# A change to a kernel

A Trainium2 kernel in raw Bass. Each change is traced through the code before it is run; then its result is given, and at the end why.

## The inputs

From the reference program:

~~~python
D_MODEL = 1024
BATCH = 1
SEQ = 256
DEPTH = 1
PLE_DIM = 256
DIFF_HEADS = 4
DIFF_HEAD_DIM = 64
DIFF_WIDTH = DIFF_HEADS * 2 * DIFF_HEAD_DIM
MOBA_HEADS = 8
MOBA_HEAD_DIM = 64
MOBA_WIDTH = MOBA_HEADS * MOBA_HEAD_DIM
MOBA_BLOCK = 256
MOBA_TOPK = 3
ROT_DIM = 16
ROPE_THETA = 500000.0
Q_CHUNK = 128
N_BRANCHES = 2
IN_COLS = 4 * DIFF_WIDTH + 4 * MOBA_WIDTH + N_BRANCHES * D_MODEL
EPS = 1e-6
SUBLN_EPS = 1e-5
D_MIX = D_MODEL
HEAD_DIM = 64
NSA_HEADS = 8
NSA_KV_HEADS = 2
NSA_WIDTH = NSA_HEADS * HEAD_DIM
KV_W = NSA_KV_HEADS * HEAD_DIM
CONV_GROUPS = 8
CONV_WIDTH = D_MIX - NSA_WIDTH
CONV_K = 3
CMP_BLK = 32
CMP_STRIDE = 16
SEL_BLK = 64
SEL_TOPN = 8
WINDOW = 512
Q_BLK = 64
FORCE_SCORE = 1e4
REL_BUCKETS = 32
REL_MAX_DIST = 128
PEER_HEADS = 8
PEER_NKEYS = 128
PEER_EXPERTS = PEER_NKEYS * PEER_NKEYS
PEER_QDIM = 128
PEER_TOPK = 16
PEER_CHUNK = 128
IN_COLS_2 = sum(IN_SIZES)
SPLIT_POINTS = tuple(int(v) for v in np.cumsum(IN_SIZES)[:-1])
def setup_inputs(seed=0):
    out = dict(first_inputs(seed))
    for name, value in second_inputs(seed + 1).items():
        if name != "x":
            out[name + "_2"] = value
    return out
def setup_inputs(seed=0):
    import zlib
    import numpy as np
    out = dict(_drawn_inputs(seed))
    spreads = {}
    factors = {'norm_g': 4.678,
     'lambda_k1': 6.171,
     'lambda_q2': 6.301,
     'lambda_k2': 2.765,
     'subln_g': 8.0,
     'ln_ffn_g_2': 4.019,
     'cmp_pe_k_2': 8.0,
     'cmp_pe_v_2': 3.416,
     'norm_attn_g_2': 4.507,
     'norm_conv_g_2': 4.831}
    for name, (base, spread) in spreads.items():
        noise = np.random.default_rng([zlib.crc32(name.encode()), seed]).standard_normal(out[name].shape)
        drawn = base * np.exp(spread * noise) if base else spread * noise
        out[name] = __import__('jax').numpy.asarray(drawn.astype(out[name].dtype))
    for name, factor in factors.items():
        out[name] = (out[name] * factor).astype(out[name].dtype)
    return out
~~~

## The kernel

This version passes the check below. Parts that the changes do not touch are left out, as marked.

~~~python
from contextlib import ExitStack
import numpy as np
import concourse.bass as bass
from concourse import mybir
F32 = mybir.dt.float32
F32R = mybir.dt.float32r
BF16 = mybir.dt.bfloat16
U32 = mybir.dt.uint32
ALU = mybir.AluOpType
ACT = mybir.ActivationFunctionType
AX = mybir.AxisListType.X
P = 128
T = 256
TT = T // P
D = 1024
KC = D // P
DH = 64
HEADS = 8
HALF = HEADS // 2
NKEYS = 128
TOPK = 16
NEG = -1e30
LOWEST = -3.0e38
LAM_INIT = 0.8 - 0.6 * float(np.exp(-0.3 * 0))
# ... lines 25 to 33 stand in the diff
CMP_N, CMP_PAD = (T - 32) // 16 + 1, 32
RING = 4
HSLOT = D // 2
TRI = P + T
V_MODS = 4
MODS_A, MODS_O, MODS_B, MODS_C = 23, 26, 34, 40
# ... lines 40 to 46 left out
ROWS = {"dv": (4, 512, T), "mv": (4, 512, T), "nv": (2, T, T)}
# ... lines 48 to 109 left out
SLOT_AT = {}
for _n, (_s, _i) in enumerate(SLOTS):
    SLOT_AT.setdefault(_s, _n)
SPLIT = {_n: _k for _k, _n in enumerate(n for n, (s, _) in enumerate(SLOTS) if s[0] not in ("ple", "cmpk", "cmpv"))}
NSPLIT = len(SPLIT)
# ... lines 115 to 120 stand in the diff
GRP = 16
GROUPS = P // GRP
LATE = (P - POOL_TILES) // GRP
PAR = {}
_at = 0
# ... lines 126 to 138 left out
def block_program(nc, x_t, p_t, params, consts, weights, c_rows, mods, w2k, w2v, pe, keys, u_t, v_rows, final_rows,
                  bias_one, c_dram, bias_dram, g_dram, out_t):
    with ExitStack() as ctx:
        def sb(name, shape, dt=F32):
            return ctx.enter_context(nc.sbuf_tensor(name, shape, dt))
        def sem(name):
            return ctx.enter_context(nc.semaphore(name))
        psum = ctx.enter_context(nc.psum_tensor("psum", [P, 8, 512], F32))
        arena = sb("arena", [P, P, T])
        ring = sb("ring", [P, RING, D])
# ... lines 149 to 156 stand in the diff
        iota = sb("iota", [P, P])
        ones = sb("ones", [P, P])
        valid = sb("valid", [P, TT])
        mod = sb("mod", [P, 48])
        gm = sb("gm", [P, 2, KC])
        std = sb("std", [P, T])
        rstd = sb("rstd", [P, T])
        small = sb("small", [P, 64])
        nmax = sb("nmax", [P, 2, 4])
        sums = sb("sums", [P, 2, 4])
        rsum = sb("rsum", [P, 2, 4])
        gsig = sb("gsig", [P, TT, 24])
        cst1 = sb("cst1", [P, 3, 16])
        top_v = sb("top_v", [P, 2, HEADS, TOPK])
        gsum = sb("gsum", [P, 3, TT * HEADS])
        eps_c = sb("eps_c", [P, 3])
        def pcol(name, a=0, n=1):
            return par[:, PAR[name][0] + a:PAR[name][0] + a + n]
        def blk(a, n=1):
            return arena[:, a, :] if n == 1 else arena[:, a:a + n, :]
        def flat(a, n):
            return arena[:, a:a + n, :].rearrange("p a b -> p (a b)")
        QK, RAW, DV, MV, SIL, SIG, OT = 0, 16, 32, 36, 40, 48, 64
        SC, PT, EX, SQ, MERGED, PLE, PTOK, TAB, MSK, REL = 72, 78, 88, 94, 102, 110, 118, 120, 122, 124
# ... lines 181 to 188 left out
        top_i = blk(105).bitcast(U32).rearrange("p (m h k) -> p m h k", m=2, h=HEADS)
# ... lines 190 to 192 left out
        best_i = blk(109)[:, 0:P].bitcast(U32).rearrange("p (h k) -> p h k", h=HEADS)
# ... lines 194 to 271 left out
        a_read = sem("a_read")
# ... lines 273 to 279 left out
        hi_done = sem("hi_done")
        lo0_done = sem("lo0_done")
        lo1_done = sem("lo1_done")
        lo2_done = sem("lo2_done")
        half_used = sem("half_used")
# ... lines 285 to 327 left out
        key_done = sem("key_done")
        key_read = sem("key_read")
        topk_step = sem("topk_step")
        picked = sem("picked")
# ... lines 332 to 337 stand in the diff
        wgt_ready = sem("wgt_ready")
        hot2_ready = sem("hot2_ready")
        wgt2_ready = sem("wgt2_ready")
        early_weighted = sem("early_weighted")
        route_done = sem("route_done")
        g_read = sem("g_read")
# ... lines 344 to 392 left out
        AT = {s: n for n, s in enumerate(a_order)}
        rope_blocks = [n for n in FIRST1 if n[1] in "qk" and n[0] in "dm"]
        VT = {s: n for n, s in enumerate(v_order)}
        NA, NVB = len(a_order), len(v_order)
# ... lines 397 to 422 left out
        def mod_at(m):
            if m >= MODS_C:
                return flat(120, 4), 4
            first, at = [x for x in ((0, MERGED), (MODS_A, RAW), (MODS_O, SIG + 8), (MODS_B, MERGED)) if x[0] <= m][-1]
# ... lines 427 to 480 left out
        def _(sp):
# ... lines 482 to 525 left out
            with sp.Fori(spill_from // RING, (spill_from + QUADS) // RING) as it:
                for s in range(RING):
                    n = it * RING + s
                    load_tile(u_t, NSLOT, s, n, ((lo1_done, NSPLIT + n - RING + 1),))
                    if s % 2:
                        sp.wait_ge(g_read, n - spill_from + 1)
                        at = (it * 2 + s // 2 - spill_from // 2) * (8 * GRP)
# ... lines 533 to 550 left out
        def _(pe_):
# ... lines 552 to 565 left out
            def mm(out, lhs, rhs, start, stop, **kw):
                return nc.tensor.matmul(out, lhs, rhs, start=start, stop=stop, **kw)
# ... lines 568 to 614 left out
            def split_projection(n, k, ready, take=take_a, done=a_done):
                out = take(n)
                for b in range(2):
                    half = half_ready(k, b)
# ... lines 619 to 644 left out
            for s in STEPS:
# ... lines 646 to 667 left out
                elif kind == "proj" and s[1] in ROWS:
                    jobs, width, cols = ROWS[s[1]]
                    k0, slots = SPLIT[SLOT_AT[s]], SLOTS_OF.get(s[1], 1)
                    take, at, done = (take_v, VT, v_done) if jobs == 4 else (take_a, AT, a_done)
# ... lines 672 to 674 left out
                    for x in range(2 * slots):
                        half = half_ready(k0 + x // 2, x % 2)
                        for j in range(jobs):
# ... lines 678 to 683 left out
                            for y in range(each):
# ... lines 685 to 687 left out
                                o, end = out[j][:, 0:cols], c == KC - 1
# ... lines 689 to 747 left out
                elif kind == "pv":
# ... lines 749 to 758 left out
                    elif p < 8:
                        v = flat(MV, 4).rearrange("p (i n) -> p i n", i=TT)
                        for i in range(TT):
                            for m in range(2):
                                o, at = out[DH * m:DH * m + DH, P * i:T], P * (p - 4) + DH * m
                                last = mm(o, v[:, i, at:at + DH], pt[:, m, T * i:T + P * i], i == 0, i == 1)
                    else:
# ... lines 766 to 769 left out
                        for w, pp in ((0, pt_of(p - 1)), (1, pt)):
                            for i in range(TT):
                                for m in range(2):
                                    o, at = out[DH * m:DH * m + DH, P * i:T], P * w + DH * m
                                    last = mm(o, v[:, i, at:at + DH], pp[:, m, T * i:T + P * i], False, w == 1 and i == 1)
                    last.then_inc(a_done, 1)
                elif kind == "subln":
                    for j in range(2):
                        pe_.wait_ge(osq_done, 2 * j + 2)
                        take_a(AT[s + (j,)])
                        mm(psum[:, AT[s + (j,)] % 2, :], ones[:, :], flat(SQ + 2 * j, 2), True, True).then_inc(a_done, 1)
# ... lines 781 to 785 left out
                elif kind == "merge":
                    pe_.wait_ge(max_done, 32)
                    for nb in range(KC):
                        k = SPLIT[SLOT_AT[s]] + nb
                        for ab in range(2):
                            n = VT[s + (2 * nb + ab,)]
                            out = take_v(n)
                            half = half_ready(k, ab)
# ... lines 794 to 806 left out
                elif kind == "cmpk":
                    pe_.wait_ge(a_read, filled("proj", "vc"))
# ... lines 809 to 818 left out
                elif kind in ("cmpk1", "cmpv1"):
                    s = (kind[:4],)
                    which = 0 if kind == "cmpk1" else 1
                    pe_.wait_ge(a_read, filled(*s, 0))
# ... lines 823 to 832 left out
                elif kind == "cmps":
                    pe_.wait_ge(a_read, filled("cmpk", 1))
# ... lines 835 to 837 left out
                    for i in range(TT):
                        for r in range(4):
                            for g in range(2):
                                at = (i * 4 + r) * CMP_PAD
# ... lines 842 to 862 left out
                elif kind == "route":
                    pe_.wait_ge(peer_in, 16)
                    pe_.wait_ge(v_read, NVB)
                    for x in range(4):
                        i, first = x // 2, 4 * (x % 2)
                        if x >= 2:
                            pe_.wait_ge(key_read, x - 1)
                        for j in range(4):
                            for m in range(2):
                                hd = first + j
                                pe_.wait_ge(a_read, filled("wq", hd))
                                last = mm(psum[:, 2 + 2 * (x % 2) + m, j * P:j * P + P],
# ... lines 875 to 884 stand in the diff
                    if b:
                        pe_.wait_ge(lo1_done, NSPLIT + n + 1)
                    else:
                        pe_.wait_ge(lo2_done, n + 1)
                    for c4 in range(4):
# ... lines 890 to 928 stand in the diff
                pe_.wait_ge(act_lo, n + 1)
                for b in range(2):
                    pe_.wait_ge(hi_done, 2 * (NSPLIT + P + n) + b + 1)
                    if b:
                        pe_.wait_ge(lo1_done, NSPLIT + P + n + 1)
                    else:
                        pe_.wait_ge(lo0_done, NSPLIT + n + 1)
                    w1, w0 = (w[:, (2 * k + b) % 4, :] for w in (w_hi, w_lo))
                    for i in range(TT):
                        out, t = y_bank(i, b), slice(P * i, P * i + P)
                        mm(out, h_hi[:, s % 4, t], w1, first, False)
                        mm(out, h_lo[:, s % 4, t], w1, False, False)
                        last = mm(out, h_hi[:, s % 4, t], w0, False, final)
                    last.then_inc(y_done if b else half_used, 1)
            def turn_residual():
                pe_.wait_ge(act_read, P)
                for k in range(4):
                    for c in range(4):
                        nb, t = 4 * (k % 2) + c, slice(P * (k // 2), P * (k // 2) + P)
                        last = nc.tensor.transpose(psum[:, XBANKS[k], c * P:c * P + P], xres[:, nb, t], ident[:, :])
# ... lines 949 to 969 left out
            for i in range(TT):
                for n in (P - 2, P - 1):
# ... lines 972 to 975 left out
                    for b in range(2):
                        if i == 0:
                            pe_.wait_ge(hi_done, 2 * (NSPLIT + P + n) + b + 1)
                            pe_.wait_ge(*((lo0_done, NSPLIT + n + 1), (lo1_done, NSPLIT + P + n + 1))[b])
# ... lines 980 to 986 left out
        def _(act):
            def empty(n, dst, func=ACT.Copy, cols=None, **kw):
                act.wait_ge(a_done, n + 1)
                src = abuf(n) if cols is None else abuf(n)[:, 0:cols]
                nc.scalar.activation(dst, src, func, **kw).then_inc(a_read, 1)
# ... lines 992 to 1003 left out
            def high(half, src):
                nc.scalar.activation(w_hi[:, half, :], src, ACT.Copy).then_inc(hi_done, 1)
            def high_slot(k, b, n):
                i, value = slot_of(n)
                act.wait_ge(slot_in[i], value)
                if k >= 2:
# ... lines 1010 to 1017 stand in the diff
                    elif b:
                        act.wait_ge(act_done, n - 1)
                    else:
                        act.wait_ge(half_used, NHALF + n - 1)
                    at = b * HSLOT
                    high((2 * (NSPLIT + s) + b) % 4, ring[:, (NSLOT + s) % RING, at:at + HSLOT])
            def high_parts(kind, chunks):
                for c in chunks:
                    src, made, free = part_of(kind, c)
                    act.wait_ge(*made)
                    act.wait_ge(*free)
                    nc.scalar.activation(h_hi[:, c, :], src, ACT.Copy).then_inc(part_hi, 1)
# ... lines 1030 to 1046 left out
            for s in STEPS:
# ... lines 1048 to 1072 left out
                elif kind == "norm":
# ... lines 1074 to 1096 left out
                    first = {0: 0, 2: 8, 3: 16}[k]
                    for c in range(KC):
                        act.wait_ge(t_ready, first + c + 1)
# ... lines 1100 to 1102 left out
                        if k:
                            sh = (0 if k == 2 else 24) + c
                            nc.scalar.activation(h_hi[:, c, :], t, ACT.Identity, bias=mod[:, sh:sh + 1]).then_inc(th_done, 1)
                        else:
                            nc.scalar.activation(h_hi[:, c, :], t, ACT.Copy).then_inc(th_done, 1)
# ... lines 1108 to 1151 left out
                elif kind == "turn":
# ... lines 1153 to 1159 left out
                    nc.scalar.activation(pt_of(p)[:, 0:m, :], turned[:, 0:m, :], ACT.Copy).then_inc(pt_done, 1)
                elif kind == "pv":
# ... lines 1162 to 1165 left out
                    if p < 4:
                        act.wait_ge(a_read, filled("pv", p))
                        act.wait_ge(a_done, filled("norm", 0, "ssq"))
                        square(blk(OT + p), blk(SQ + p), osq_done)
                    if p > 8:
                        act.wait_ge(a_read, filled("pv", p))
                        act.wait_ge(x1_ssq, 1)
                        square(blk(OT + 4 + (p - 9) // 2), blk(SQ + 4 + (p - 9) // 2), osq_done)
                elif kind == "subln":
                    for j in range(2):
                        n = AT[s + (j,)]
                        act.wait_ge(a_done, n + 1)
                        nc.scalar.activation(flat(SQ + 2 * j, 2), psum[:, n % 2, :], ACT.Sqrt, scale=1.0 / P,
                                             bias=eps_c[:, 1:2]).then_inc(a_read, 1)
# ... lines 1180 to 1190 left out
                elif kind in ("cmpk", "cmpv"):
# ... lines 1192 to 1195 left out
                    nc.scalar.activation(pebias[which], hid[:, 2, 0:1], ACT.Copy).then_inc(cmp_bias, 1)
                    act.wait_ge(cmp_bias, which + 1)
                    act.wait_ge(zero_set, 1)
                    nc.scalar.activation(h1[which][:, :, 0:CMP_N], hid[:, 0:2, :], ACT.Gelu_apprx_tanh, bias=pebias[which]).then_inc(a_read, 1)
                elif kind in ("cmpk1", "cmpv1"):
# ... lines 1201 to 1203 left out
                    else:
# ... lines 1205 to 1210 left out
                        last.then_inc(a_read, 1)
                elif kind == "cmpt":
                    act.wait_ge(cmp_step, 2)
                    nc.scalar.activation(cpt, turned[:, :, 0:T], ACT.Copy).then_inc(pt_done, 1)
# ... lines 1215 to 1229 left out
                elif kind == "route":
                    for n in range(2):
                        high_u(n, n, True)
                    for x in range(4):
                        i, first = x // 2, 4 * (x % 2)
                        act.wait_ge(key_done, x + 1)
                        banks = psum[:, 2 + 2 * (x % 2):4 + 2 * (x % 2), :]
                        nc.scalar.activation(scores_of(i)[:, :, first:first + 4, :],
                                             banks.rearrange("p m (j k) -> p m j k", j=4), ACT.Copy)\
                            .then_inc(key_read, 1)
            def gelu(s, n):
# ... lines 1241 to 1260 stand in the diff
                for t in range(4):
                    col = sel_w2[:, 4 * q + t:4 * q + t + 1] if isinstance(q, int) else sel_w2[:, bass.ds(q * 4 + t, 1)]
                    last = nc.scalar.activation(wgt[2][:, s % 2, t, :], hot2[:, s % 2, t, :], ACT.Copy, scale=col)
# ... lines 1264 to 1270 stand in the diff
                    act.wait_ge(spilled[s // 2], 16 * more)
                act.wait_ge(early_weighted, q + 1)
                dst = stage[:, s // 2, :, 4 * (s % 2):4 * (s % 2) + 4, :].rearrange("p r t g -> p t r g")
                nc.scalar.activation(dst, late_of(psum[:, GBANKS[s], :]), ACT.Copy).then_inc(g_read, 1)
            first = POOL_TILES + COPY_LAG
            for s in range(4):
                high_u(s, first + s, False)
                gelu(s + 2, first + s - 2)
                third_weights(s, COPY_LAG + s)
                copy_quad(s, s, None)
            with act.Fori(first // 4 + 1, (POOL_TILES + QUADS) // 4) as it:
                for s in range(4):
                    high_u(s, it * 4 + s, False)
                    gelu(s + 2, it * 4 + s - 2)
                    third_weights(s, it * 4 + s - POOL_TILES)
                    copy_quad(s, it * 4 + s - first, it - first // 4)
# ... lines 1287 to 1297 stand in the diff
                    if first:
                        act.wait_ge(*((half_used, NHALF + P + n - 1), (act_done, P + n - 1))[b])
                    elif b:
                        act.wait_ge(y_done, n - 1)
                    else:
                        act.wait_ge(half_used, NHALF + P + n - 1)
                    at = b * HSLOT
                    high((2 * (NSPLIT + P + s) + b) % 4, ring[:, (NSLOT + P + s) % RING, at:at + HSLOT])
            def high_act(s, n, count, first):
                if count is not None:
                    act.wait_ge(weighted, count)
                if first:
                    act.wait_ge(early_weighted, QUADS)
                    act.wait_ge(half_used, NHALF + P)
                else:
                    act.wait_ge(y_done, n - 3)
                nc.scalar.activation(h_hi[:, s, :], arena[:, n, :], ACT.Copy).then_inc(act_hi, 1)
            for s in range(4):
# ... lines 1316 to 1322 stand in the diff
                        high_v(s, it * 4 + s, False)
                        high_act(s, it * 4 + s, None if b <= POOL_TILES else it * 2 + s // 2 + 1 - POOL_TILES // 2, False)
            act_tiles(4, 28)
            for n in range(28, 48):
                high_v(n % 4, n, False)
                high_act(n % 4, n, None, False)
                if n < 32:
# ... lines 1330 to 1332 left out
                    nc.scalar.activation(x_rows[:, k // 2, half_of(k % 2)], psum[:, XBANKS[k], :], ACT.Copy).then_inc(xt_read, 1)
                if n in (40, 41):
                    b = n - 40
                    act.wait_ge(gate_row_done, b + 1)
                    nc.scalar.activation(gate_row[:, half_of(b)], psum[:, XBANKS[b], :], ACT.Copy).then_inc(gate_row_read, 1)
            act_tiles(48, P - 4)
            for n in range(P - 4, P):
                high_v(n % 4, n, False, (0,) if n == P - 1 else (0, 1))
                high_act(n % 4, n, n // 2 + 1 - POOL_TILES // 2, False)
# ... lines 1342 to 1358 left out
        def _(pool):
            def low(k, half, src, hi_value, done):
                pool.wait_ge(hi_done, hi_value)
# ... lines 1362 to 1372 left out
            for s in STEPS:
# ... lines 1374 to 1413 left out
                elif kind == "proj" and s[1] in rope_blocks:
                    b = rope_blocks.index(s[1])
                    pool.wait_ge(small_in, 16 * 8)
                    pool.wait_ge(a_read, filled(*s))
# ... lines 1418 to 1501 left out
        def _(dve):
# ... lines 1503 to 1559 left out
            for s in STEPS:
# ... lines 1561 to 1584 left out
                elif kind == "norm":
# ... lines 1586 to 1607 left out
                    first = {0: 0, 2: 8, 3: 16}[k]
# ... lines 1609 to 1653 left out
                elif kind == "scores":
# ... lines 1655 to 1662 left out
                    for m in range(2):
                        for i in range(TT):
                            cols, n = slice(0, P) if i == 0 else slice(P, TRI), 2 * m + i
                            add = mask[:, cols] if p < 8 else sheet[:, (p - 8) // 2 + 4 * m, P * (1 - i):T]
# ... lines 1667 to 1702 left out
                elif kind == "subh":
                    hd = s[1]
# ... lines 1705 to 1713 left out
                elif kind == "merge":
                    for nb in range(KC):
# ... lines 1716 to 1727 left out
                        v.tensor_tensor(m_, m_, sb_, ALU.add).then_inc(merged_ready, 1)
                elif kind == "out1":
                    for nb in range(KC):
# ... lines 1731 to 1737 left out
                        v.tensor_tensor(xres[:, nb, :], vbuf(n), xres[:, nb, :], ALU.add).then_inc(v_read, 1)
                elif kind == "gate":
# ... lines 1740 to 1745 left out
                    for nb in range(KC):
# ... lines 1747 to 1751 left out
                        dve.wait_ge(a_read, filled(*s, nb))
                        v.tensor_tensor(blk(PLE + nb), blk(PLE + nb), blk(SIG + nb), ALU.mult).then_inc(ple_step, 1)
                        dve.wait_ge(ple_step, nb + 1)
                        v.tensor_tensor(blk(MERGED + nb), xres[:, nb, :], blk(PLE + nb), ALU.add).then_inc(x_ready, 1)
# ... lines 1756 to 1761 left out
                elif kind == "cmps":
# ... lines 1763 to 1776 left out
                    v.tensor_reduce(cst1[:, 1, :], maps, AX, ALU.add).then_inc(cmp_vec, 1)
# ... lines 1778 to 1780 left out
                    for i in range(TT):
                        g = gsig[:, i, :].rearrange("p (h b) -> p h b", b=3)[:, :, 0]
                        dve.wait_ge(a_read, filled("gates"))
# ... lines 1784 to 1814 left out
                elif kind == "out2":
                    dve.wait_ge(mod_done, 24)
                    for nb in range(KC):
                        lows(ahead_in(s, nb))
                        if nb >= 3:
# ... lines 1820 to 1822 left out
                            v.tensor_tensor(blk(SQ), blk(SQ), blk(SQ + nb - 2), ALU.add).then_inc(squares_summed, 1)
                        if nb == KC - 1:
                            lows(first_wq + 1)
                        n = VT[s + (nb,)]
# ... lines 1827 to 1849 stand in the diff
                dve.wait_ge(key_read, 2 * i + 2)
# ... lines 1851 to 1892 stand in the diff
            v.tensor_copy(gsum[:, 0, :], best[:, :, 0]).then_inc(topk_step, 1)
# ... lines 1894 to 1899 stand in the diff
            v.reciprocal(gsum[:, 2, :], gsum[:, 1, :]).then_inc(topk_step, 1)
            dve.wait_ge(topk_step, at + 4)
            for i in range(TT):
# ... lines 1903 to 1908 stand in the diff
            v.tensor_copy(high_part, piece).then_inc(sel_read, 1)
            dve.wait_ge(sel_read, 2)
            v.tensor_tensor(rest, sel_w[0], high_part, ALU.subtract).then_inc(sel_read, 1)
            dve.wait_ge(sel_read, 3)
            v.tensor_copy(sel_w[0], high_part)
# ... lines 1914 to 1931 left out
            def weigh_early(q):
                dve.wait_ge(route_done, q + 1)
                if q == 0:
                    dve.wait_ge(act_read, POOL_TILES)
                a = arena[:, 0:POOL_TILES, 4 * q:4 * q + 4]
# ... lines 1937 to 1947 stand in the diff
                v.tensor_tensor(a, a, g_back[:, 2 * k:2 * k + 2, :], ALU.mult).then_inc(weighted, 1)
            def low_v(s, n, final=False):
                def low_act():
                    dve.wait_ge(act_hi, n + 1)
                    v.tensor_tensor(h_lo[:, s % 4, :], arena[:, n, :], h_hi[:, s % 4, :].bitcast(F32), ALU.subtract)\
                        .then_inc(act_lo, 1)
                low(2 * (NSPLIT + P + s) % 4, ring[:, (NSLOT + P + s) % RING, 0:HSLOT], 2 * (NSPLIT + P + n) + 1)
                if final:
                    low_act()
                dve.wait_ge(hi_done, 2 * (NSPLIT + P + n) + 2)
                half = (2 * (NSPLIT + P + s) + 1) % 4
                v.tensor_tensor(w_lo[:, half, :], ring[:, (NSLOT + P + s) % RING, HSLOT:D], w_hi[:, half, :].bitcast(F32),
                                ALU.subtract).then_inc(lo1_done, 1)
# ... lines 1961 to 1963 left out
            def low_group(j, between=None):
                for s in range(24):
# ... lines 1966 to 1968 left out
                    if s == between:
                        dve.wait_ge(y_done, 28)
                        dve.wait_ge(mod_done, 48)
                        for c in range(KC):
                            last = v.tensor_scalar(diag[:, c, :], ident[:, :], mod[:, 40 + c:41 + c], None, ALU.mult)
# ... lines 1974 to 1982 stand in the diff
            with dve.Fori(2, LATE) as j:
                low_group(j)
            with dve.Fori(LATE * 24 // 4, P // 4 - 1) as it:
                for s in range(4):
                    low_v(s, it * 4 + s)
# ... lines 1988 to 1992 left out
            def row_sum(i):
                dve.wait_ge(row_squared, 2 * i + 2)
                v.tensor_tensor(small[:, 20 + i:21 + i], small[:, 16 + 2 * i:17 + 2 * i], small[:, 17 + 2 * i:18 + 2 * i],
                                ALU.add).then_inc(row_ssq, 1)
            def add_gated(i):
# ... lines 1998 to 2003 left out
                for b in range(2):
                    dve.wait_ge(y_scaled, 2 * i + b + 1)
                    x = x_rows[:, i, half_of(b)]
                    v.tensor_tensor(x, x, y_gated[:, i, half_of(b)], ALU.add).then_inc(x3_ready, 1)
# ... lines 2008 to 2060 left out
def stream(x):
    w1, w2 = x["w_in"][0], x["w_in_2"][0]
    heads = [0, 4, 1, 5, 2, 6, 3, 7]
    at = np.cumsum([0, 512, 128, 128, 128, 128, 128, 128, 24, 512, 512, 512])
# ... lines 2065 to 2099 left out
        elif k in ("cmpk", "cmpv"):
# ... lines 2101 to 2154 left out
~~~

## The check

Each version is built for the chip and then run in the instruction-level simulator with its race detector on. The run must end, and the outputs must be finite and agree with the reference within bounds. A version can fail by a data race, a semaphore race, a deadlock, NaN or inf, wrong values, a read of memory that it has not written, or a refusal by the build. The simulator fills memory that was never written with NaN and refuses most reads of bytes that still belong to an earlier tile.

## Change 1, to the kernel above

~~~diff
--- before.py
+++ after.py
@@ -25,9 +25,10 @@
 EPS, SUBLN_EPS = 1e-6, 1e-5
 SCALE = DH ** -0.5
 UBANKS = (0, 1, 0, 1)
+WIDE_EARLY, WIDE_LATE = (0, 1, 2, 3), (0, 1, 6, 7)
 GBANKS = (2, 3, 6, 7)
 XBANKS = (0, 1, 6, 7)
-SOFT_TILE, SEL_TILE = 40, 44
+SOFT_TILE, SEL_TILE = 44, 44
 TILE_STEPS = 12
 SOFT_STEP = 2 * TILE_STEPS + 2
 TOPK_STEPS = SOFT_STEP + 3
@@ -115,6 +116,9 @@
 SLOT_OF_SPLIT = {_k: _n for _n, _k in SPLIT.items()}
 FILLERS = {("wq",): 15}
 POOL_TILES = 48
+WIDE_FROM, LATE_TILE = 8, POOL_TILES + T // 4
+SKIPPED = LATE_TILE - POOL_TILES + WIDE_FROM
+TILE_CYCLES, FIRST_CYCLES = 2660, 5300
 LAST_MODS = [54 + 8 * i for i in range(8)]
 QUADS = T // 4
 COPY_LAG = 4
@@ -149,8 +153,8 @@
         xres = sb("xres", [P, KC, T])
         w_hi = sb("w_hi", [P, 4, HSLOT], F32R)
         w_lo = sb("w_lo", [P, 4, HSLOT], F32R)
-        h_hi = sb("h_hi", [P, KC, T], F32R)
-        h_lo = sb("h_lo", [P, KC, T], F32R)
+        h_parts = sb("h_parts", [P, KC, 2, T], F32R)
+        h_hi, h_lo = h_parts[:, :, 0, :], h_parts[:, :, 1, :]
         s_sb = sb("s_sb", [P, TT * 2 * HEADS * NKEYS])
         par = sb("par", [P, NPAR])
         ident = sb("ident", [P, P])
@@ -332,6 +336,8 @@
         soft_exp = sem("soft_exp")
         act_done = sem("act_done")
         act_read = sem("act_read")
+        u_copied = sem("u_copied")
+        u_summed = sem("u_summed")
         sel_done = sem("sel_done")
         sel_read = sem("sel_read")
         hot1_ready = sem("hot1_ready")
@@ -875,10 +881,11 @@
                                           blk(QP + hd)[DH * m:DH * m + DH, P * i:P * i + P],
                                           ring_keys[DH * m:DH * m + DH, hd, :], True, True)
                         last.then_inc(key_done, 1)
-            def u_tile(s, n, first):
+            def u_tile(s, n, free=None):
                 k = NSPLIT + s
-                if not first:
-                    pe_.wait_ge(act_read, n - 1)
+                if free is None:
+                    free = act_read, n - 1
+                pe_.wait_ge(*free)
                 out = psum[:, UBANKS[s % 4], 0:T]
                 for b in range(2):
                     pe_.wait_ge(hi_done, 2 * (NSPLIT + n) + b + 1)
@@ -890,39 +897,64 @@
                         c = 4 * b + c4
                         last = split_mms(out, (2 * k + b) % 4, c4 * P, (h_hi[:, c, :], h_lo[:, c, :]), c == 0, c == KC - 1)
                     last.then_inc(act_done if b else half_used, 1)
-            def u_tiles(a, b):
+            def wide_tile(s, n, bank, free):
+                k = NSPLIT + s
+                if free is not None:
+                    pe_.wait_ge(*free)
+                for b in range(2):
+                    pe_.wait_ge(hi_done, 2 * (NSPLIT + n) + b + 1)
+                    if b:
+                        pe_.wait_ge(lo1_done, NSPLIT + n + 1)
+                    else:
+                        pe_.wait_ge(lo2_done, n + 1)
+                    for c4 in range(4):
+                        c, half, at = 4 * b + c4, (2 * k + b) % 4, c4 * P
+                        mm(psum[:, bank, :], w_hi[:, half, at:at + P], h_parts[:, c, :, :].rearrange("p a t -> p (a t)"),
+                           c == 0, False)
+                        last = mm(psum[:, bank, 0:T], w_lo[:, half, at:at + P], h_hi[:, c, :], False, c == KC - 1)
+                    last.then_inc(act_done if b else half_used, 1)
+            def wide_tiles(a, b, banks, ahead_of):
                 with pe_.Fori(a // 4, b // 4) as it:
                     for s in range(4):
-                        u_tile(s, it * 4 + s, False)
+                        wide_tile(s, it * 4 + s, banks[s], (u_summed, it * 4 + s - ahead_of - 3))
             pe_.wait_ge(a_read, NA)
             for s in range(4):
-                u_tile(s, s, s < 2)
-            u_tiles(4, SEL_TILE)
+                u_tile(s, s, (a_read, NA) if s < 2 else None)
+            with pe_.Fori(1, WIDE_FROM // 4) as it:
+                for s in range(4):
+                    u_tile(s, it * 4 + s)
+            for s in range(4):
+                wide_tile(s, WIDE_FROM + s, WIDE_EARLY[s], (key_read, 3) if s >= 2 else (act_read, WIDE_FROM - 1 + s))
+            wide_tiles(WIDE_FROM + 4, SEL_TILE, WIDE_EARLY, WIDE_FROM)
             pe_.wait_ge(topk_step, TOPK_STEPS)
             for k in range(3):
                 for i in range(TT):
                     at = ((k % 2) * TT + i) * P
                     last = nc.tensor.transpose(psum[:, 4 + k // 2, at:at + P], sel[:, i, k, :], ident[:, :])
             last.then_inc(sel_done, 1)
-            u_tiles(SEL_TILE, POOL_TILES)
+            wide_tiles(SEL_TILE, POOL_TILES, WIDE_EARLY, WIDE_FROM)
             def quad(s, q, first):
                 pe_.wait_ge(hot1_ready, q + 1)
                 pe_.wait_ge(wgt_ready, q + 1)
                 pe_.wait_ge(wgt2_ready, q + 1)
                 if not first:
                     pe_.wait_ge(g_read, q - 3)
+                elif s < 2:
+                    pe_.wait_ge(u_summed, POOL_TILES - 1 + s - WIDE_FROM)
                 for j in range(4):
                     for x in range(3):
                         last = mm(psum[:, GBANKS[s], j * P:j * P + P], hot1[:, s % 2, j, :], wgt[x][:, s % 2, j, :], x == 0, x == 2)
                 last.then_inc(route_done, 1)
             for s in range(4):
-                u_tile(s, POOL_TILES + s, False)
+                u_tile(s, POOL_TILES + s, (u_summed, POOL_TILES - 3 + s - WIDE_FROM) if s < 2 else None)
                 quad(s, s, True)
             with pe_.Fori(POOL_TILES // 4 + 1, (POOL_TILES + QUADS) // 4) as it:
                 for s in range(4):
-                    u_tile(s, it * 4 + s, False)
+                    u_tile(s, it * 4 + s)
                     quad(s, it * 4 + s - POOL_TILES, False)
-            u_tiles(POOL_TILES + QUADS, P)
+            for s in range(4):
+                wide_tile(s, LATE_TILE + s, WIDE_LATE[s], ((act_read, LATE_TILE - 1 + s), (g_read, QUADS - 3 + s))[s >= 2])
+            wide_tiles(LATE_TILE + 4, P, WIDE_LATE, SKIPPED)
             def v_tile(s, n, first, final):
                 k = NSPLIT + P + s
                 pe_.wait_ge(act_hi, n + 1)
@@ -1010,8 +1042,10 @@
                     who, value = half_free[k - 2, b]
                     act.wait_ge(who, value)
                 high((2 * k + b) % 4, ring[:, i, b * HSLOT:b * HSLOT + HSLOT])
-            def high_u(s, n, first):
+            def high_u(s, n, first, summed=None):
                 for b in range(2):
+                    if b and summed is not None:
+                        act.wait_ge(u_summed, summed)
                     act.wait_ge(slot_in[(NSLOT + s) % RING], slot_count(NSLOT + s, n - s))
                     if first:
                         act.wait_ge(*half_free[NSPLIT - 2 + s, b])
@@ -1241,20 +1275,38 @@
                 act.wait_ge(act_done, n + 1)
                 nc.scalar.activation(arena[:, n, :], psum[:, UBANKS[s % 4], 0:T], ACT.Gelu_apprx_tanh)\
                     .then_inc(act_read, 1)
-            def u_loop(a, b):
+            def copy_wide(bank, n):
+                act.wait_ge(act_done, n + 1)
+                nc.scalar.activation(arena[:, n, :], psum[:, bank, 0:T], ACT.Copy).then_inc(u_copied, 1)
+            def gelu_wide(n, count=None):
+                if count is not None:
+                    act.wait_ge(u_summed, count)
+                nc.scalar.activation(arena[:, n, :], arena[:, n, :], ACT.Gelu_apprx_tanh).then_inc(act_read, 1)
+            def wide_loop(a, b, banks, ahead_of):
                 with act.Fori(a // 4, b // 4) as it:
                     for s in range(4):
-                        high_u(s, it * 4 + s, False)
-                        gelu(s + 2, it * 4 + s - 2)
+                        n = it * 4 + s
+                        high_u(s, n, False, n - 3 - ahead_of)
+                        copy_wide(banks[(s + 2) % 4], n - 2)
+                        gelu_wide(n - 4)
             act.wait_ge(key_done, 4)
+            for s in range(2, 4):
+                high_u(s, s, False)
+                gelu(s + 2, s - 2)
+            with act.Fori(1, WIDE_FROM // 4) as it:
+                for s in range(4):
+                    high_u(s, it * 4 + s, False)
+                    gelu(s + 2, it * 4 + s - 2)
             for s in range(4):
-                if s >= 2:
-                    high_u(s, s, False)
-                    gelu(s + 2, s - 2)
-            u_loop(4, SOFT_TILE)
+                high_u(s, WIDE_FROM + s, False)
+                if s < 2:
+                    gelu(s + 2, WIDE_FROM + s - 2)
+                else:
+                    copy_wide(WIDE_EARLY[s - 2], WIDE_FROM + s - 2)
+            wide_loop(WIDE_FROM + 4, SOFT_TILE, WIDE_EARLY, WIDE_FROM)
             act.wait_ge(topk_step, SOFT_STEP)
             nc.scalar.activation(blk(106), blk(106), ACT.Exp).then_inc(soft_exp, 1)
-            u_loop(SOFT_TILE, POOL_TILES)
+            wide_loop(SOFT_TILE, POOL_TILES, WIDE_EARLY, WIDE_FROM)
             act.wait_ge(sel_read, 6)
             def third_weights(s, q):
                 act.wait_ge(hot2_ready, q + 1)
@@ -1264,7 +1316,12 @@
                 last.then_inc(wgt2_ready, 1)
             for s in range(COPY_LAG):
                 high_u(s, POOL_TILES + s, False)
-                gelu(s + 2, POOL_TILES + s - 2)
+                if s < 2:
+                    copy_wide(WIDE_EARLY[s + 2], POOL_TILES - 2 + s)
+                for n in ((4, 3), (2,), (1,), ())[s]:
+                    gelu_wide(POOL_TILES - n, POOL_TILES - n + 1 - WIDE_FROM)
+                if s >= 2:
+                    gelu(s + 2, POOL_TILES + s - 2)
                 third_weights(s, s)
             def copy_quad(s, q, more):
                 if s % 2 == 0 and more is not None:
@@ -1287,11 +1344,14 @@
             for s in range(COPY_LAG):
                 n = POOL_TILES + QUADS + s
                 high_u(s, n, False)
-                gelu(s + 2, n - 2)
+                if s < 2:
+                    gelu(s + 2, n - 2)
+                else:
+                    copy_wide(WIDE_LATE[s - 2], n - 2)
                 copy_quad(s, n - first, (n - first) // 4)
             act.wait_ge(mod_done, 48)
-            u_loop(first + QUADS, P)
-            gelu(2, P - 2)
+            wide_loop(LATE_TILE + 4, P, WIDE_LATE, SKIPPED)
+            copy_wide(WIDE_LATE[2], P - 2)
             def high_v(s, n, first, halves=(0, 1)):
                 for b in halves:
                     act.wait_ge(slot_in[(NSLOT + P + s) % RING], slot_count(NSLOT + P + s, n - s))
@@ -1316,7 +1376,8 @@
                 high_v(s, s, s < 2)
                 high_act(s, s, None, True)
                 if s == 0:
-                    gelu(3, P - 1)
+                    copy_wide(WIDE_LATE[3], P - 1)
+                gelu_wide(P - 4 + s, P - 3 + s - SKIPPED)
             def act_tiles(a, b):
                 with act.Fori(a // 4, b // 4) as it:
                     for s in range(4):
@@ -1827,23 +1888,47 @@
                         dve.wait_ge(v_done, n + 1)
                         v.scalar_tensor_tensor(xres[:, nb, :], vbuf(n), mod[:, 16 + nb:17 + nb], xres[:, nb, :],
                                                ALU.mult, ALU.add).then_inc(v_read, 1)
-            def best16(pieces, values, index):
+            def sum_wide(n, bank, count):
+                dve.wait_ge(u_copied, count)
+                v.tensor_tensor(arena[:, n, :], psum[:, bank, T:2 * T], arena[:, n, :], ALU.add).then_inc(u_summed, 1)
+            cycles, tile = 0, WIDE_FROM
+            def spent(elements, more=64):
+                nonlocal cycles, tile
+                cycles += elements + more
+                while tile < SOFT_TILE - 2 and cycles >= FIRST_CYCLES + tile * TILE_CYCLES:
+                    cycles += T + 120
+                    sum_next(tile + 1)
+            def sum_next(end):
+                nonlocal tile
+                while tile < end:
+                    sum_wide(tile, WIDE_EARLY[tile % 4], tile + 1 - WIDE_FROM)
+                    tile += 1
+            def best16(pieces, values, index, width):
                 for s_, v_ in zip(pieces, values):
                     last = v.max(v_[:, 0:8], s_)
+                    if s_ is not pieces[-1]:
+                        spent(width)
                 last.then_inc(topk_step, 1)
                 yield
                 for s_, v_, i_ in zip(pieces, values, index):
                     v.max_index(i_[:, 0:8], v_[:, 0:8], s_)
+                    spent(width, 120)
                 for s_, v_ in zip(pieces, values):
                     last = v.match_replace(s_, v_[:, 0:8], s_, LOWEST)
+                    if s_ is not pieces[-1]:
+                        spent(width, 120)
                 last.then_inc(topk_step, 1)
                 yield
                 for s_, v_ in zip(pieces, values):
                     last = v.max(v_[:, 8:16], s_)
+                    if s_ is not pieces[-1]:
+                        spent(width)
                 last.then_inc(topk_step, 1)
                 yield
                 for s_, v_, i_ in zip(pieces, values, index):
                     last = v.max_index(i_[:, 8:16], v_[:, 8:16], s_)
+                    if s_ is not pieces[-1]:
+                        spent(width, 120)
                 last.then_inc(topk_step, 1)
                 yield
             for i in range(TT):
@@ -1851,42 +1936,52 @@
                 at = TILE_STEPS * i
                 mh = [(m, hd) for m in range(2) for hd in range(HEADS)]
                 for _ in best16([scores_of(i)[:, m, hd, :] for m, hd in mh], [top_v[:, m, hd, :] for m, hd in mh],
-                                [top_i[:, m, hd, :] for m, hd in mh]):
+                                [top_i[:, m, hd, :] for m, hd in mh], NKEYS):
+                    spent(NKEYS)
                     at += 1
                     dve.wait_ge(topk_step, at)
                 v.tensor_copy(top_v1, top_v[:, 1, :, :]).then_inc(picked, 1)
                 v.tensor_copy(top_f, top_i[:, :, :, :])
+                spent(P + T, 200)
                 dve.wait_ge(picked, 5 * i + 1)
                 n = 2 * HEADS * NKEYS
                 cand = s_sb[:, n * i:n * i + n].rearrange("p (h a b) -> p h a b", h=HEADS, a=TOPK)
                 v.tensor_tensor(cand, bc(top_v[:, 0, :, :].unsqueeze(3), [P, HEADS, TOPK, TOPK]),
                                 bc(top_v1.unsqueeze(2), [P, HEADS, TOPK, TOPK]), ALU.add)\
                     .then_inc(topk_step, 1)
+                spent(8 * T)
                 at += 1
                 dve.wait_ge(topk_step, at)
                 cands = s_sb[:, n * i:n * i + n].rearrange("p (h c) -> p h c", h=HEADS)
                 for _ in best16([cands[:, hd, :] for hd in range(HEADS)], [best_v[:, i, hd, :] for hd in range(HEADS)],
-                                [best_i[:, hd, :] for hd in range(HEADS)]):
+                                [best_i[:, hd, :] for hd in range(HEADS)], T):
+                    spent(T)
                     at += 1
                     dve.wait_ge(topk_step, at)
                 v.tensor_single_scalar(best_p[:, 0, :, :], best_i[:, :, :], 4, ALU.logical_shift_right)
                 v.tensor_single_scalar(best_p[:, 1, :, :], best_i[:, :, :], 15, ALU.bitwise_and).then_inc(topk_step, 1)
                 dve.wait_ge(topk_step, at + 1)
                 v.tensor_copy(best_f, best_p[:, :, :, :]).then_inc(topk_step, 1)
+                spent(3 * T, 400)
                 dve.wait_ge(topk_step, at + 2)
                 dve.wait_ge(key_done, 4)
                 for k in range(2):
                     v.tensor_tensor(cmp_of(k), bc(best_f[:, k, :, :].unsqueeze(3), [P, HEADS, TOPK, TOPK]),
                                     bc(iota[:, 0:TOPK].unsqueeze(1).unsqueeze(1), [P, HEADS, TOPK, TOPK]), ALU.is_equal)\
                         .then_inc(picked, 1)
+                    spent(8 * T)
                 for k in range(2):
                     dve.wait_ge(picked, 5 * i + k + 2)
                     v.tensor_tensor(cmp_of(k), cmp_of(k), bc(top_f[:, k, :, :].unsqueeze(2), [P, HEADS, TOPK, TOPK]),
                                     ALU.mult).then_inc(picked, 1)
+                    spent(8 * T)
                 for k in range(2):
                     dve.wait_ge(picked, 5 * i + k + 4)
                     last = v.tensor_reduce(sel[:, i, k, :].rearrange("p (h k) -> p h k", h=HEADS), cmp_of(k), AX, ALU.add)
+                    if k == 0:
+                        spent(8 * T)
                 last.then_inc(topk_step, 1)
+                spent(8 * T)
                 dve.wait_ge(topk_step, at + 3)
             at = 2 * TILE_STEPS
             best = best_v[:, :, :, :].rearrange("p i h k -> p (i h) k")
@@ -1894,6 +1989,7 @@
             dve.wait_ge(topk_step, at + 1)
             v.tensor_tensor(best, best, bc(gsum[:, 0, :].unsqueeze(2), [P, TT * HEADS, TOPK]), ALU.subtract)\
                 .then_inc(topk_step, 1)
+            sum_next(SOFT_TILE - 2)
             dve.wait_ge(soft_exp, 1)
             v.tensor_reduce(gsum[:, 1, :], best, AX, ALU.add).then_inc(topk_step, 1)
             dve.wait_ge(topk_step, at + 3)
@@ -1903,6 +1999,7 @@
                 last = v.tensor_tensor(sel[:, i, 2, :].rearrange("p (h k) -> p h k", h=HEADS), best_v[:, i, :, :],
                                        bc(gsum[:, 2, HEADS * i:HEADS * i + HEADS].unsqueeze(2), [P, HEADS, TOPK]), ALU.mult)
             last.then_inc(topk_step, 1)
+            sum_next(SEL_TILE)
             dve.wait_ge(sel_done, 1)
             v.tensor_copy(piece, sel_w[0]).then_inc(sel_read, 1)
             dve.wait_ge(sel_read, 1)
@@ -1937,11 +2034,15 @@
                 v.tensor_tensor(a, early_of(psum[:, GBANKS[q % 4], :]), a, ALU.mult).then_inc(early_weighted, 1)
             for q in range(QUADS):
                 one_hots(q)
+                if q < 2:
+                    sum_next(POOL_TILES - 2 + 2 * q)
                 if q >= 1:
                     weigh_early(q - 1)
                 if POOL_TILES + q in LAST_MODS:
                     modulation(MODS_C + LAST_MODS.index(POOL_TILES + q))
             weigh_early(QUADS - 1)
+            for n in range(LATE_TILE, P - 1):
+                sum_wide(n, WIDE_LATE[n % 4], n + 1 - SKIPPED)
             def weigh(j, k):
                 dve.wait_ge(g_in, j * 16 + 16)
                 a = arena[:, bass.ds(POOL_TILES + j * GRP + 2 * k, 2), :]
@@ -1974,9 +2075,12 @@
                         last.then_inc(diag_done, 1)
             dve.wait_ge(lo1_done, NSPLIT + P)
             low_v(0, 0)
-            dve.wait_ge(act_read, P)
+            sum_wide(P - 1, WIDE_LATE[3], P - SKIPPED)
+            dve.wait_ge(act_read, LATE_TILE)
             for s in range(1, 24):
                 low_v(s, s)
+                if s == 5:
+                    dve.wait_ge(act_read, P)
                 if s in WEIGH_AT:
                     weigh(0, s // 2)
             low_group(1, 8)
~~~

### Trace

1. Hunks in order.
- Constants: `WIDE_EARLY` (0,1,2,3), `WIDE_LATE` (0,1,6,7), `SOFT_TILE` 40→44; `WIDE_FROM` 8, `LATE_TILE` 112, `SKIPPED` 72.
- `h_hi`, `h_lo` become two views of `h_parts`; new semaphores `u_copied`, `u_summed`.
- PE: `u_tile` takes its wait as an argument; `wide_tile`/`wide_tiles` are new; quads 0 and 1 gain a wait.
- ACT: `high_u` gains a `summed` wait; `copy_wide`, `gelu_wide`, `wide_loop` replace `u_loop`.
- DVE: `sum_wide`, `spent`, `sum_next` are threaded through the top-k code, `one_hots`, the end of the quads and the v phase.

2. Arithmetic of a wide tile. `mm(psum[:, bank, :], w_hi..., h_parts[:, c, :, :]...)` puts w_hi·h_hi in columns 0:256 and w_hi·h_lo in 256:512; the second matmul adds w_lo·h_hi to 0:256. ACT copies the left half, and DVE adds `psum[:, bank, T:2 * T]`. The three products are hi·hi, hi·lo and lo·hi. The output is 512 fp32, exactly one bank. `c == 0` starts only on the full-width matmul, so bits are cleared once and all 512 columns are then set; the narrow one accumulates. The right half never gets a stop flag; the Trainium skill states that `last_mm` has no observable effect on hardware.

3. Operands and space. `h_parts` is [P, 8, 2, 256] F32R, the bytes of the two old tensors. Row c is 512 contiguous elements. `sum_wide` has one PSUM and one SBUF input, legal on VectorE. `gelu_wide` works in place at identical addresses.

4. Early banks on PE. Tiles 8 and 9 take banks 0 and 1, last held by tiles 6 and 7. The waits are `act_read` 7 and 8, so tile 6, then tile 7, has been read. Tiles 10 and 11 take banks 2 and 3, last held by key scores x=2; `key_read` 3 covers x=0,1,2. Tile 12 waits `u_summed` 12-8-3 = 1, which is tile 8; tile 28 waits 17, which is tile 24 (24-7); tile 47 waits 36, tile 43. Each is the previous holder of its bank.

5. Does the DVE read collide with ACT on a bank? `dve.wait_ge(u_copied, count)` with count `tile + 1 - WIDE_FROM` is 1 for tile 8 and 40 for tile 47, so the copy is complete first. PE returns only after the sum. That closes it.

6. ACT counts. Before the loop, s=2,3 copy tiles 8 and 9. At n=12: `high_u` waits `u_summed` 1, copies tile 10 from `banks[2]`, runs gelu on 8. At n=13: waits 2, copies 11, gelu 9. At n=43: waits 32 (tile 39), copies 41, gelu 39. The gelu always follows a sum of its own tile, and the wait sits in the b=1 half just ahead of it on the same queue. `act_read` stays in tile order.

7. Deadlock around the softmax? DVE raises `topk_step` to 26 and then calls `sum_next(42)`, needing `u_copied` 34, tile 41. ACT copies 41 at n=43, before its wait on `SOFT_STEP` = 26. Then DVE waits `soft_exp`, goes to 29 and calls `sum_next(44)`, needing tile 43 copied. ACT does that at n=45, needing `high_u(45)`: tile 43 finished on PE, and `u_summed` 34 (tile 41). PE runs tiles through 43 before `topk_step` 29. At n=46 ACT needs tile 44, which PE starts after 29 and the selection transposes; 29 precedes `sum_next(44)` on DVE. No cycle.

8. Sums inside the top-k. A sum placed early waits for ACT to copy tile n. That copy comes after a wait on the sum of tile n-2, and PE's tile n after the sum of n-4; both lie earlier in DVE's order. ACT is past `key_done` 4 without DVE's selection results. In `best16`, `spent` is skipped after the last piece wherever `last.then_inc` follows, and the semaphore stays on the intended instruction, the one held in `last`. `cycles` and `tile` belong to the enclosing function, so `nonlocal` holds.

9. Turn to the quads. ACT s=0: `high_u(48)`, copy 46, gelu 44 (count 37), gelu 45 (38), third weights 0. DVE: `one_hots(0)`, `sum_next(46)` giving 37 and 38 from copies already issued. ACT s=1 copies 47 and then waits 39 for gelu 46; DVE runs `one_hots(1)` and `sum_next(48)`, giving 39 and 40, before `weigh_early(0)`. ACT s=2 runs gelu 47 (40), then 48. `weigh_early(0)` waits `act_read` 48, which needs only PE tile 48 for `high_u(50)`. PE tile 48 waits 48-3-8 = 37 (tile 44, bank 0), tile 49 waits 38. Quad 0 on bank 2 waits 39 (tile 46), quad 1 on bank 3 waits 40 (tile 47). All four are exact.

10. Late tiles. Tile 112 waits `act_read` 111 (tile 110, bank 0), 113 waits 112. Tile 114 on bank 6 waits `g_read` 63 (quad 62), 115 waits 64 (quad 63); `copy_quad` first waits `early_weighted`, so DVE's read of the bank is included. ACT issues copy 112 and quad 62 at s=2, copy 113 and quad 63 at s=3, before anything needs tile 114. Tile 116 waits 116-72-3 = 41; the first late sum is number 41. At n=127 ACT waits 52 (tile 123), copies 125, gelu 123; then it copies 126.

11. Does the v phase overwrite operands still being read? `high_act(0)` writes `h_hi[:, 0, :]` after `half_used` NHALF+128. Half 0 of tile 127 reads chunks 0 to 3 of both parts; half 1 reads chunks 4 to 7. DVE's `low_act` on `h_lo` waits `act_hi`, hence the same point. Chunks do not meet.

12. The last tiles. DVE sums 112 to 126, waits for tile 127's lows (ACT made `high_u(127)` after count 52), runs `low_v(0, 0)`, which needs `high_v(0)` and `high_act(0)`, both ahead of ACT's copy 127, then sums 127. ACT gelus 124 to 127 wait 53, 54, 55, 56; the last sum gives 56. DVE needs `act_read` 112 before `weigh(0, ...)`, which touches tiles 48 to 63, and 128 at s=5, before later groups. ACT's s=2,3 need `y_done` 1 and 2, from v tiles 0 and 1, whose lows DVE issues at s=0,1. No cycle. `turn_residual` waits `act_read` P before reusing banks 0,1,6,7.

13. Moving `SOFT_TILE` lets arena tiles 38 to 41 be written before the softmax step. The addresses of `cmp_of` and `sel_w` are left out; printed scratch such as `top_i` at 105 and `best_i` at 109 lies above 48. Nothing printed conflicts.

14. Forecast: no fault found. The riskiest new access is PE's reuse of banks 2 and 3 by the quads while wide sums may still read them; `pe_.wait_ge(u_summed, POOL_TILES - 1 + s - WIDE_FROM)` closes it. What remains is unprinted arena placement. The version should pass.

Verdict before the run: it passes the check (chance of passing: 85 in 100).

### Result

The version passed the check. It also gave the right result on a Trainium2 chip.

## Why change 1 passed

A near version deadlocked:

~~~text
DeadlockException: Deadlock detected!
simulate(): machine quiescent with 6 timeline(s) still parked — deadlock:
  Core 0: DVE waits for ACT, ACT waits for PE, PE waits for DVE.
  The program has branches, so an instruction said to be still to come may never run.
  Core 0: DVE is stuck at I-12884 (EventSemaphore, just before kernel.py:1573): act_read (Sem185) is 127 and must be >= 128. ACT I-9436 (Activation, kernel.py:1284) would add 1, but comes 5 instructions after I-9428, where ACT is stuck.
[cut]
~~~

From that version to this one:

~~~diff
--- before.py
+++ after.py
@@ -2077,7 +2077,9 @@
             low_v(0, 0)
             sum_wide(P - 1, WIDE_LATE[3], P - SKIPPED)
-            dve.wait_ge(act_read, P)
+            dve.wait_ge(act_read, LATE_TILE)
             for s in range(1, 24):
                 low_v(s, s)
+                if s == 5:
+                    dve.wait_ge(act_read, P)
                 if s in WEIGH_AT:
                     weigh(0, s // 2)
~~~

The tail of the u phase is where it could most easily break. ACT runs the gelu of tile 127 at s=3, behind `high_v(3, 3, False)`. That call waits `half_used` at NHALF+P+2 and `y_done` at 2, so PE must get through v tile 1, whose low parts DVE makes in `low_v(1, 1)`.

The near version put `dve.wait_ge(act_read, P)` before that `low_v`. The message shows it: `act_read` "is 127 and must be >= 128", and the ACT instruction that would add 1 comes 5 after the one where ACT is stuck. DVE waits for ACT, ACT for PE, PE for DVE. That the stuck ACT wait is in `high_v(3, ...)` and PE's in v tile 1 is likely; the message does not name them.

Here DVE first waits only `LATE_TILE`, 112, raised by the gelu of tile 111. It then runs `low_v` 1 to 5, and waits for P at `if s == 5:`. By then `low_v(5, 5)` has needed `high_v(5, ...)`, which ACT issues after the gelu of tile 127, so the wait closes no cycle. In the kernel before the change, `gelu(3, P - 1)` stood at s == 0, ahead of those waits.

The rule, that a wait must not precede work its own increment needs, comes from the code and message.

The trace in hindsight. Step 12 decided it: ACT's s=2 and 3 "need `y_done` 1 and 2", DVE makes those lows at s=0 and 1, and 128 is asked only at s=5. 

Recounted: sums 37 to 40 are tiles 44 to 47, 41 is tile 112, 52 is tile 123, 56 is tile 127. Step 14 named the quads' reuse of banks 2 and 3 as the riskiest access; the near run points to step 12's place.

Step 13 rested on left-out addresses, and step 12 on the left-out end of `low_v`. The pass settles both for the simulator, and the right result on the chip agrees.

To carry over. When the last activations of one phase are moved among the first tiles of the next, check that no engine waits for their full count before issuing the work that those activations' own queue is waiting for.
